# A change to a kernel

A Trainium2 kernel in Tile for eight cores. Each change is traced through the code before it is run; then its result is given, and at the end why.

## The inputs

From the reference program:

~~~python
D_MODEL = 2048
BATCH = 1
SEQ = 256
DEPTH = 2
N_MIXERS = 3
D_FF = 4 * D_MODEL
NORM_EPS = 1e-6
ROPE_THETA = 500000.0
ROPE_FRACTION = 4
NEG_INF = -1e30
NSA_HEAD_DIM = 128
NSA_HEADS = D_MODEL // NSA_HEAD_DIM
NSA_KV_GROUPS = 4
NSA_CMP_BLOCK = 32
NSA_CMP_STRIDE = 16
NSA_SEL_BLOCK = 64
NSA_TOP_N = 16
NSA_WINDOW = 512
NSA_WIN_BLOCK = 128
NSA_QUERY_CHUNK = 64
NSA_FORCE_BONUS = 1e4
NSA_IN = (NSA_HEADS + 6 * NSA_KV_GROUPS) * NSA_HEAD_DIM + 3 * NSA_HEADS
GLA_HEADS = 4
GLA_KEY_DIM = D_MODEL // 2 // GLA_HEADS
GLA_VAL_DIM = D_MODEL // GLA_HEADS
GLA_GATE_RANK = 16
GLA_TAU = 16.0
GLA_CHUNK = 64
GLA_IN = GLA_HEADS * (2 * GLA_KEY_DIM + 2 * GLA_VAL_DIM) + GLA_GATE_RANK
SWA_HEAD_DIM = 64
SWA_HEADS = D_MODEL // SWA_HEAD_DIM
SWA_KV_HEADS = 4
SWA_WINDOW = 128
SWA_BLOCK = 128
SWA_IN = (SWA_HEADS + 2 * SWA_KV_HEADS) * SWA_HEAD_DIM
N_A = (DEPTH + N_MIXERS - 1) // N_MIXERS
N_B = (DEPTH + N_MIXERS - 2) // N_MIXERS
N_C = DEPTH // N_MIXERS
def setup_float32(seed: int = 0) -> dict:
    key = jax.random.key(0)
    keys = iter(jax.random.split(key, 32))
    def normal(shape, scale):
        return scale * jax.random.normal(next(keys), shape, jnp.float32)
    def gain(shape):
        return jnp.ones(shape, jnp.float32) + normal(shape, 0.05)
    nd = NSA_HEAD_DIM
    return {
        "x": normal((BATCH, SEQ, D_MODEL), 1.0),
        "norm_mix": gain((DEPTH, D_MODEL)),
        "norm_mlp": gain((DEPTH, D_MODEL)),
        "mlp_w_up": normal((DEPTH, D_MODEL, D_FF), D_MODEL ** -0.5),
        "mlp_w_down": normal((DEPTH, D_FF, D_MODEL), D_FF ** -0.5),
        "nsa_w_in": normal((N_A, D_MODEL, NSA_IN), D_MODEL ** -0.5),
        "nsa_w_out": normal((N_A, NSA_HEADS * nd, D_MODEL), (NSA_HEADS * nd) ** -0.5),
        "nsa_q_norm": gain((N_A, nd)),
        "nsa_k_norm": gain((N_A, 3, nd)),
        "nsa_cmp_pe": normal((N_A, 2, NSA_CMP_BLOCK, nd), 0.1),
        "nsa_cmp_w1": normal((N_A, 2, NSA_CMP_BLOCK * nd, nd), (NSA_CMP_BLOCK * nd) ** -0.5),
        "nsa_cmp_w2": normal((N_A, 2, nd, nd), nd ** -0.5),
        "gla_w_in": normal((N_B, D_MODEL, GLA_IN), D_MODEL ** -0.5),
        "gla_w_gate_up": normal((N_B, GLA_GATE_RANK, GLA_HEADS * GLA_KEY_DIM), GLA_GATE_RANK ** -0.5),
        "gla_b_gate": normal((N_B, GLA_HEADS * GLA_KEY_DIM), 0.01),
        "gla_o_norm": gain((N_B, GLA_VAL_DIM)),
        "gla_w_out": normal((N_B, GLA_HEADS * GLA_VAL_DIM, D_MODEL), (GLA_HEADS * GLA_VAL_DIM) ** -0.5),
        "swa_w_in": normal((N_C, D_MODEL, SWA_IN), D_MODEL ** -0.5),
        "swa_w_out": normal((N_C, SWA_HEADS * SWA_HEAD_DIM, D_MODEL), (SWA_HEADS * SWA_HEAD_DIM) ** -0.5),
        "swa_q_norm": gain((N_C, SWA_HEAD_DIM)),
        "swa_k_norm": gain((N_C, SWA_HEAD_DIM)),
        "swa_sinks": normal((N_C, SWA_HEADS), 0.5),
    }
def setup_float32(seed=0):
    import zlib
    import numpy as np
    out = dict(_drawn_inputs(seed))
    spreads = {}
    factors = {'nsa_q_norm': 5.045, 'nsa_k_norm': 5.561, 'gla_b_gate': 8.0, 'gla_o_norm': 3.089}
    for name, (base, spread) in spreads.items():
        noise = np.random.default_rng([zlib.crc32(name.encode()), seed]).standard_normal(out[name].shape)
        drawn = base * np.exp(spread * noise) if base else spread * noise
        out[name] = __import__('jax').numpy.asarray(drawn.astype(out[name].dtype))
    for name, factor in factors.items():
        out[name] = (out[name] * factor).astype(out[name].dtype)
    return out
def setup_inputs():
    return {k: jnp.asarray(v).astype(jnp.bfloat16) for k, v in setup_float32(0).items()}
~~~

## The kernel

This version passes the check below. Parts that the changes do not touch are left out, as marked.

~~~python
from contextlib import ExitStack
import numpy as np
import ml_dtypes
import concourse.bass as bass
from concourse import mybir
bf = mybir.dt.bfloat16
f16 = mybir.dt.float16
f32 = mybir.dt.float32
i16 = mybir.dt.int16
AF = mybir.ActivationFunctionType
OP = mybir.AluOpType
AX = mybir.AxisListType
G = [list(range(8))]
D = 2048
EPS = 1e-6
RANKS = ("core_a", "core_b", "hbm")
def input_shard_spec():
    return {
        "norm_mlp": (None, RANKS),
        "mlp_w_up": (None, None, RANKS),
        "mlp_w_down": (None, RANKS, None),
        "nsa_w_out": (None, None, RANKS),
# ... lines 23 to 32 left out
    c16 = np.eye(128, dtype=np.float16)
# ... lines 34 to 40 left out
    c32 = np.zeros((32, 512 + 64), np.float32)
# ... lines 42 to 53 left out
def kernel(tc, ins, outs):
    nc = tc.nc
    V, A, PE, SP, PL = nc.vector, nc.scalar, nc.tensor, nc.sync, nc.gpsimd
    c16n, cbn, c32n = _consts()
    with ExitStack() as st:
# ... lines 59 to 62 left out
        OUTER = {"big8", "wch", "xres", "pay", "payx", "gsq", "dg", "bc1", "u", "rl", "ss", "r2", "rsq2", "wo", "prt"}
        def ps(dt=f32, tag="misc"):
            return psp.tile([128, 512 if dt == f32 else 1024], dt, tag=tag, bufs=5 if tag == "acc" else 3, name="ps" + tag)
        def S(shape, dt, tag=None, bufs=None):
            cnt[0] += 1
            kw = {}
            if tag:
                kw["tag"] = tag
            if bufs:
                kw["bufs"] = bufs
            pool = sb if tag in OUTER else cur[0]
            return pool.tile(shape, dt, name=f"s{cnt[0]}", **kw)
        def mm(out, l, r, start, stop, skip=False):
            return PE.matmul(out, l, r, start=start, stop=stop, skip_group_check=skip)
        flip = [0]
        def evac(out, in_):
            flip[0] ^= 1
            if flip[0]:
                V.tensor_copy(out, in_)
            else:
                A.activation(out, in_, AF.Copy)
        def behind(load, trig):
            tc.add_manual_dep(load.ins, trig.ins.name, mybir.DependencyInfo(mybir.DependencyClass.Sync, mybir.DependencyReason.DATA), reason="load turn")
        A.preload_act_table_set("natural_log_exp_and_others")
        pid = SP.partition_id()
        grp = pid // 2
        par = pid % 2
        slot = V.partition_id() // 2 * 2
        slot_a = A.partition_id() // 2 * 2
        xt = S([128, 2, D], bf, "big8", 2)
        CB = S([128, 416], bf)
        C16 = S([128, 128], f16)
        C32 = S([32, 576], f32)
        VG = S([16, 128], bf)
        VR = S([32, 128], bf)
        SP.dma_start(out=xt[:, 0, :], in_=ins["x"][0, 0:128, :])
        A.dma_start(out=CB[:], in_=nc.inline_tensor(cbn, name="cb")[:, :])
        A.dma_start(out=VG[:], in_=ins["norm_mix"][0, :].rearrange("(k p) -> k p", p=128))
        SP.dma_start(out=xt[:, 1, :], in_=ins["x"][0, 128:256, :])
        id16 = C16[:]
        idb, msk, cmk, tri = CB[:, :128], CB[:, 128:256], CB[:, 256:288], CB[:, 288:416]
        cosq, sinq = C32[:, 0:256], C32[:, 256:512]
        cosc, sinc = C32[:, 512:527], C32[:, 528:543]
        rotm = C32[:, 544:576]
        PL.memset(VR[:], 0.0)
        pe_t = S([16, 2, 128], bf)
        PL.dma_start(out=C32[:], in_=nc.inline_tensor(c32n, name="c32")[:, :])
        PL.dma_start(out=VR[22:23, :], in_=ins["nsa_q_norm"][0:1, :])
        PL.dma_start(out=VR[24:25, :], in_=ins["nsa_k_norm"][0, 0:1, :])
        PL.dma_start(out=pe_t[:], in_=ins["nsa_cmp_pe"][0, 0, :, :].rearrange("(h l) d -> l h d", h=2))
        PL.dma_start(out=C16[:], in_=nc.inline_tensor(c16n, name="c16")[:, :])
        PL.dma_start(out=VR[16:20, :], in_=ins["norm_mlp"][:, :].rearrange("l (a p) -> (l a) p", p=128))
        PL.dma_start(out=VR[27:29, :], in_=ins["gla_o_norm"][0, :].rearrange("(a p) -> a p", p=128))
        SP.dma_start(out=VR[23:24, :], in_=ins["nsa_k_norm"][0, bass.ds(par + 1, 1), :])
        SP.dma_start(out=VR[20:22, :], in_=ins["norm_mix"][1, bass.ds(pid * 256, 256)].rearrange("(a p) -> a p", p=128))
        xo = S([128, 2, 256], bf)
        onesb = S([128, 128], bf)
        onesm = S([128, 128], bf)
        ones32 = S([128, 256], f32)
# ... lines 122 to 124 left out
        vg = S([128, 16], f32)
        vf = S([128, 32], f32)
        GBh = [S([128, 8, 256], bf) for _ in range(2)]
        HX = [S([128, 8, 258], bf) for _ in range(2)]
        RS = [S([128, 8, 256], bf) for _ in range(2)]
        CM = S([128, 8, 32], bf)
        ES = [S([128, 8, 2], bf) for _ in range(2)]
# ... lines 132 to 138 left out
        def ld(out, in_, trig=None, depth=3):
            d = SP.dma_start(out=out, in_=in_)
            if len(recent) >= depth:
                behind(d, recent[-depth])
            if trig is not None:
                behind(d, trig)
            recent.append(d)
            return d
        nsa_pool = tc.sbuf_pool(name="nsa", bufs=1)
        cur[0] = nsa_pool.__enter__()
        wn = S([128, 16, 648], bf, "win", 1)
        w_in = ins["nsa_w_in"]
        def wload(dst, off, n):
            return ld(wn[:, :, dst:dst + n], w_in[0, :, bass.ds(off, n)].rearrange("(k p) c -> p k c", p=128))
# ... lines 153 to 156 left out
            ld(w1[i * 64:(i + 1) * 64, :, :], ins["nsa_cmp_w1"][0, 0, i * 2048:(i + 1) * 2048, :].rearrange("(l j e) c -> j l (e c)", j=64, e=2))
        w2 = S([128, 128], bf)
        ld(w2[:], ins["nsa_cmp_w2"][0, 0, :, :])
        wload(512, par * 1024 + grp * 128 + 3584, 128)
        wload(640, pid * 6 + 5120, 6)
        wload(128, pid * 256, 256)
        ld(xo[:], ins["x"][0, :, bass.ds(pid * 256, 256)].rearrange("(t p) c -> p t c", p=128))
        def mk(n):
            return [S([128, 4096], bf, "wch", 9) for _ in range(n)]
        def up_load(ws, l, i, trig=None):
            src = ins["mlp_w_up"][l, :, :].rearrange("(r a p) f -> a p r f", a=2, p=128)[i // 2]
            dst = ws[i][:].rearrange("p (r f) -> p r f", r=4)
            for j in (0, 2):
                ld(dst[:, j:j + 2, :], src[:, 4 * (i % 2) + j:4 * (i % 2) + j + 2, :], trig)
        def dn_load(ws, l, i, trig=None):
            for j in range(2):
                o = i * 256 + j * 128
                ld(ws[i][:, j * 2048:(j + 1) * 2048], ins["mlp_w_down"][l, o:o + 128, :], trig)
# ... lines 175 to 177 left out
                ld(dst[:, j:j + 8, :], s2[:, j:j + 8, :], trig)
        up1, dn1 = mk(4), mk(4)
        wo1 = S([128, 16, 256], bf, "wo", 1)
        with tc.collective(replica_groups=G, shared_outs=[t[:] for t in GBh + HX + RS + ES + [CM]], sems=24) as cc:
            semi = [0]
            def xchg(dst, src, kind="repeat"):
                s = cc.sems[semi[0]]
# ... lines 185 to 190 left out
            def rsqrt(out, in_, scale, n, bias=eps1):
                t = S([128, n], f32, f"rsq{n}", 2)
                A.activation(t[:], in_, AF.Ln, bias=bias, scale=scale)
                A.activation(out, t[:], AF.Exp, scale=-0.5)
            pvg = ps(bf)
            PE.transpose(pvg[:, :16], VG[:, :], idb[:16, :16])
            V.tensor_copy(vg[:], pvg[:, :16])
            ssq = S([128, 2, 2], f32)
            rs0 = S([128, 2], f32)
            h0 = S([128, 16, 256], f16, "big8", 2)
            dgx = S([128, 2, 128], f16)
            for t in range(2):
                junk = S([128, 2, 1024], bf, "prt", 2)
                A.activation(junk[:, 0, :], xt[:, t, :1024], AF.Square, accum_out=ssq[:, t, 0:1])
                V.scalar_tensor_tensor(junk[:, 1, :], xt[:, t, 1024:], 1.0, xt[:, t, 1024:], OP.mult, OP.mult, accum_out=ssq[:, t, 1:2])
                V.tensor_scalar(ssq[:, t, 1:2], ssq[:, t, 1:2], 1.0 / D, EPS, OP.mult, OP.add)
                rsqrt(rs0[:, t:t + 1], ssq[:, t, 0:1], 1.0 / D, 1, bias=ssq[:, t, 1:2])
                V.tensor_scalar(dgx[:, t, :], idb, rs0[:, t:t + 1], None, OP.mult)
                for kq in range(4):
                    p = ps(f32, "acc")
                    for i in range(4):
                        k = kq * 4 + i
                        mm(p[:, i * 128:(i + 1) * 128], xt[:, t, k * 128:(k + 1) * 128], dgx[:, t, :], True, True)
                    if kq == 1 or (kq == 3 and t == 0):
                        for i in range(4):
                            k = kq * 4 + i
                            A.activation(h0[:, k, t * 128:(t + 1) * 128], p[:, i * 128:(i + 1) * 128], AF.Copy, scale=vg[:, k:k + 1])
                    else:
                        k = kq * 4
                        V.tensor_tensor(h0[:, k:k + 4, t * 128:(t + 1) * 128], p[:].rearrange("p (i f) -> p i f", i=4), vg[:, k:k + 4].unsqueeze(2).to_broadcast([128, 4, 128]), OP.mult)
            pvr = ps(bf)
            PE.transpose(pvr[:, :32], VR[:, :], idb[:32, :32])
            V.tensor_copy(vf[:], pvr[:, :32])
# ... lines 224 to 234 left out
            def proj(p, i, w, c, hk, n=128):
                for k in range(16):
                    mm(p[:n, i * 256:(i + 1) * 256], w[:, k, c:c + n], hk(k), k == 0, k == 15)
            hk0 = lambda k: h0[:, k, :]
            def normrope(p, gain, out, n=256, cs=cosq, sn=sinq, m=1):
                w = m * n
                raw = S([128, 512], f32, "nr_raw", 1)
                V.tensor_scalar(raw[:, :w], p, gain, None, OP.mult)
                sq = S([128, 512], bf, "nr_sq", 1)
                A.activation(sq[:, :w], p, AF.Square)
                rot = ps()
                mm(rot[:32, :w], rotm, raw[:32, :w], True, True)
                ms = ps()
                mm(ms[:, :w], onesm[:], sq[:, :w], True, True)
                r = S([128, 512], f32, "nr_r", 1)
                A.activation(r[:, :w], ms[:, :w], AF.Ln, bias=eps1)
                A.activation(r[:, :w], r[:, :w], AF.Exp, scale=-0.5)
                t1 = S([32, 512], f32, "nr_t1", 1)
                v3 = lambda ap: ap.rearrange("p (m n) -> p m n", m=m)
                bc = lambda ap: ap.unsqueeze(1).to_broadcast([32, m, n])
                V.tensor_tensor(v3(raw[:32, :w]), v3(raw[:32, :w]), bc(cs), OP.mult)
                V.tensor_tensor(v3(t1[:, :w]), v3(rot[:32, :w]), bc(sn), OP.mult)
                V.tensor_tensor(raw[:32, :w], raw[:32, :w], t1[:, :w], OP.add)
                V.tensor_tensor(out[:, :w], raw[:, :w], r[:, :w], OP.mult)
            kown = S([128, 256], f16)
            pk = ps(f32, "acc")
            proj(pk, 0, wn, 0, hk0)
            normrope(pk[:, :256], vf[:, 23:24], kown)
            KV0, KV1 = RS[0], RS[1]
            xchg(KV0[:], kown[:])
            cAB = S([128, 2, 240], bf)
            pc = ps(f32, "acc")
# ... lines 267 to 269 left out
            pc = ps(f32, "acc")
# ... lines 271 to 296 left out
            V.memset(cmp_[:], 0.0)
            V.tensor_copy(cmp_[:, :15], pkc[:, :15])
            xchg(CM[:], cmp_[:].bitcast(bf))
            vown = S([128, 2, 128], bf)
            zg = S([128, 2, 2, 3], f32)
            for t in range(2):
                p = ps(f32, "acc")
# ... lines 304 to 306 left out
                A.activation(zg[:, t].rearrange("p h j -> p (h j)"), p[:, 128:134], AF.Exp, scale=-1.0)
            xchg(KV1[:], vown[:].rearrange("p t d -> p (t d)"))
            V.tensor_scalar(zg[:], zg[:], 1.0, None, OP.add)
            qT = S([128, 512], f16)
            pq = ps(f32, "acc")
            proj(pq, 0, wn, 128, hk0)
            proj(pq, 1, wn, 256, hk0)
            normrope(pq[:, :], vf[:, 22:23], qT, m=2)
            w2d(wo1, ins["nsa_w_out"][0, :, :])
            for i in range(4):
                up_load(up1, 0, i)
            for i in range(4):
                dn_load(dn1, 0, i)
            kT = S([128, 2, 256], f16)
            V.tensor_copy(kT[:], KV0[:].bitcast(f16)[:, bass.ds(slot, 2), :])
            cl = S([128, 2, 16], f32)
            V.tensor_copy(cl[:], CM[:].bitcast(f32)[:, bass.ds(slot, 2), :])
            kcT = S([128, 16], f16)
            normrope(cl[:, 0, :15], vf[:, 24:25], kcT, n=15, cs=cosc, sn=sinc)
            pvc = ps()
            PE.transpose(pvc[:15, :128], cl[:, 1, :15], id32)
            vc = S([16, 128], bf)
            V.tensor_copy(vc[:15, :], pvc[:15, :128])
            vw_ = S([128, 2, 2, 128], bf)
            A.activation(vw_[:].rearrange("p a t d -> p a (t d)"), KV1[:, bass.ds(slot_a, 2), :], AF.Copy)
            xres = [S([128, 256], f32, "xres", 4) for _ in range(2)]
            pxo = ps(bf)
            for t in range(2):
                for a in range(2):
                    PE.transpose(pxo[:, t * 256 + a * 128:t * 256 + (a + 1) * 128], xo[:, t, a * 128:(a + 1) * 128], idb)
            for t in range(2):
                V.tensor_copy(xres[t][:], pxo[:, t * 256:(t + 1) * 256])
            qs_ = lambda h, t: qT[:, h * 256 + t * 128:h * 256 + (t + 1) * 128]
            rsc = S([128, 2, 2], f32)
            P2c = S([128, 2, 2, 16], f16)
# ... lines 342 to 346 left out
                    mm(pcs[:, o:o + 15], idb, cmk[:, t * 16:t * 16 + 15], False, True)
            ngc = S([128, 4], f32)
            V.tensor_reduce(ngc[:], pcs[:, :64].rearrange("p (b c) -> p b c", c=16)[:, :, :15], AX.X, OP.max, negate=True)
            for h in range(2):
                for t in range(2):
                    o = (h * 2 + t) * 16
                    A.activation(P2c[:, h, t, :15], pcs[:, o:o + 15], AF.Exp, bias=ngc[:, h * 2 + t:h * 2 + t + 1], accum_out=rsc[:, t, h:h + 1])
            fc = S([128, 2, 2], f32)
            V.tensor_tensor(fc[:], rsc[:], zg[:, :, :, 0], OP.mult)
            V.reciprocal(fc[:], fc[:])
            V.tensor_scalar(fc[:, 0, :], fc[:, 0, :], hasc, None, OP.mult)
            pct = ps(f16)
            V.tensor_tensor(P2c[:, :, :, :15], P2c[:, :, :, :15], fc[:].rearrange("p t h -> p h t").unsqueeze(3).to_broadcast([128, 2, 2, 15]), OP.mult)
            for h in range(2):
                for t in range(2):
                    PE.transpose(pct[:15, (h * 2 + t) * 128:(h * 2 + t + 1) * 128], P2c[:, h, t, :15], id16)
            pcT = S([16, 512], f16)
            V.tensor_copy(pcT[:15, :], pct[:15, :512])
            def att0():
                p = ps(f32, "acc")
                for h in range(2):
# ... lines 368 to 373 left out
                P = S([128, 4, 128], f16)
                rsw = S([128, 2, 2], f32)
                for b in range(4):
                    A.activation(P[:, b, :], p[:, b * 128:(b + 1) * 128], AF.Exp, bias=ng[:, b:b + 1], accum_out=rsw[:, b // 2, b % 2:b % 2 + 1])
                fac = S([128, 2, 2], f32)
                V.tensor_tensor(fac[:], rsw[:], zg[:, 0, :, 1:3], OP.mult)
                V.reciprocal(fac[:], fac[:])
                V.tensor_tensor(P[:], P[:], fac[:].rearrange("p h a -> p (h a)").unsqueeze(2).to_broadcast([128, 4, 128]), OP.mult)
                pt = ps(f16, "acc")
                for b in range(4):
                    PE.transpose(pt[:, b * 128:(b + 1) * 128], P[:, b, :], id16)
                PT = S([128, 512], f16)
                V.tensor_copy(PT[:, :256], pt[:, :256])
                A.activation(PT[:, 256:], pt[:, 256:512], AF.Copy)
                po = ps()
                for h in range(2):
                    o = po[:, h * 128:(h + 1) * 128]
                    mm(o, vc[:15, :], pcT[:15, h * 256:h * 256 + 128], True, False)
                    for a in range(2):
                        mm(o, vw_[:, a, 0, :], PT[:, (h * 2 + a) * 128:(h * 2 + a + 1) * 128], False, a == 1)
                pay = S([128, 256], bf, "pay", 2)
                V.tensor_copy(pay[:], po[:, :256])
                return xchg(GBh[0][:], pay[:])
            def att1():
                ng = S([128, 2, 2], f32)
                P = S([128, 4, 256], f16)
                rsw = S([128, 2, 2], f32)
                for h in range(2):
                    p = ps(f32, "acc")
# ... lines 403 to 405 left out
                    V.tensor_reduce(ng[:, h, :], p[:].rearrange("p (a k) -> p a k", a=2), AX.X, OP.max, negate=True)
                    for a in range(2):
                        A.activation(P[:, h * 2 + a, :], p[:, a * 256:(a + 1) * 256], AF.Exp, bias=ng[:, h, a:a + 1], accum_out=rsw[:, h, a:a + 1])
                fac = S([128, 2, 2], f32)
                V.tensor_tensor(fac[:], rsw[:], zg[:, 1, :, 1:3], OP.mult)
                V.reciprocal(fac[:], fac[:])
                PT = S([128, 2, 512], f16)
                pt = ps(f16, "acc")
                po = ps()
                for h in range(2):
                    V.tensor_tensor(P[:, 2 * h:2 * h + 2, :], P[:, 2 * h:2 * h + 2, :], fac[:, h, :].unsqueeze(2).to_broadcast([128, 2, 256]), OP.mult)
                    for b in range(4):
                        PE.transpose(pt[:, h * 512 + b * 128:h * 512 + (b + 1) * 128], P[:, 2 * h + b // 2, (b % 2) * 128:(b % 2 + 1) * 128], id16)
                    V.tensor_copy(PT[:, h, :256], pt[:, h * 512:h * 512 + 256])
# ... lines 420 to 423 left out
                        mm(o, vw_[:, b // 2, b % 2, :], PT[:, h, b * 128:(b + 1) * 128], False, b == 3)
                pay = S([128, 256], bf, "pay", 2)
                V.tensor_copy(pay[:], po[:, :256])
                return xchg(GBh[1][:], pay[:])
            att0()
            att1()
            nsa_pool.__exit__(None, None, None)
            gla_pool = tc.sbuf_pool(name="gla", bufs=1, reuse_waits="tile")
            cur[0] = gla_pool.__enter__()
# ... lines 433 to 444 left out
                pp = ps(f32, "acc")
# ... lines 446 to 465 left out
                pp = [ps(f32, "acc") for _ in range(2)]
# ... lines 467 to 483 left out
                    p = ps(f32, "acc")
# ... lines 485 to 493 left out
                    p = ps(f32, "acc")
                    for k in range(8):
                        c = (k % 2) * 2048 + b * 512
                        mm(p[:], u[:, k, :], ws[k // 2][:, c:c + 512], k == 0, k == 7)
                    evac(part[:, 2 * b:2 * b + 2, :].rearrange("p a t -> p (a t)"), p[:])
                return xchg(RS[t][:], part[:], "rearrange")
            def total(t):
                p = ps()
                for r in range(8):
                    mm(p[:, :256], idb, RS[t][:, r, :], r == 0, r == 7)
# ... lines 504 to 507 left out
                V.tensor_tensor(v2(xn_[:]), v2(p[:, :256]), r2b[:].unsqueeze(1).to_broadcast([128, 2, 128]), OP.mult)
                V.tensor_tensor(xn_[:], xn_[:], xold[:], OP.add)
                return xn_
            man = st.enter_context(tc.manual_schedule(engines={mybir.EngineType.PE}))
            x1, x2, x3 = [None, None], [None, None], [None, None]
            x1[0], _ = outproj(0, wo1, GBh, xres[0], 16)
            g = up(up1, 0)
# ... lines 515 to 527 left out
            KD = [S([128, 2, 16, 32], bf) for _ in range(2)]
# ... lines 529 to 553 left out
            CL = 40.0 * 16.0
# ... lines 555 to 561 left out
            def gla(t):
                T = lambda tag, n=256: S([128, n], f32, f"g{tag}", 1)
# ... lines 564 to 566 left out
                bank1, bank2 = ps(f32, "acc"), ps(f32, "acc")
# ... lines 568 to 582 left out
                fm(t, bank1[:, 256:512], wgq, (0, 128))
                kq = T("kq", 512)
                V.tensor_tensor(kq[:].rearrange("p (b t) -> p b t", b=4), bank1[:].rearrange("p (b t) -> p b t", b=4), rgb[:].unsqueeze(1).to_broadcast([128, 4, 128]), OP.mult)
                c3 = cum[:].rearrange("p (b i) -> p b i", i=32)
                c4 = cum[:].rearrange("p (a b i) -> p a b i", a=2, i=32)
                b3 = lambda x_: x_[:].rearrange("p (b i) -> p b i", i=32)
                d2 = T("d2")
                V.tensor_tensor(b3(d2), c3, c3[:, :, 31:32].to_broadcast([128, 8, 32]), OP.subtract)
                A.activation(d2[:], d2[:], AF.Exp, scale=-1.0 / 16)
                d1 = T("d1")
                V.tensor_tensor(b3(d1), c3, c3[:, :, 15:16].to_broadcast([128, 8, 32]), OP.subtract)
# ... lines 594 to 604 left out
                F = S([128, 2, 4, nj], f32)
# ... lines 606 to 616 left out
                if t:
                    KA = S([128, 2, 16, 32], bf)
# ... lines 619 to 625 left out
                pr = ps(f32, "acc")
# ... lines 627 to 658 left out
                ess = S([128, 1], f32)
                V.tensor_copy(ess[:], pss[:, :1])
                xchg(ES[t][:], ess[:].bitcast(bf))
                pay = S([128, 256], bf, "pay", 2)
                V.tensor_tensor(pay[:], po[:, :256], gs[:], OP.mult)
                xchg(GBh[t][:], pay[:])
                yield
            def o_norm(t):
                sh = S([128, 4], f32)
                sg = ES[t][:].bitcast(f32).rearrange("p (h e) t -> p h (e t)", e=2)
                V.tensor_tensor(sh[:], sg[:, :, 0], sg[:, :, 1], OP.add)
                rh = S([128, 4], f32)
                rsqrt(rh[:], sh[:], 1.0 / 512, 4)
                dg = S([128, 4, 128], f32)
                V.tensor_tensor(dg[:], id32.unsqueeze(1).to_broadcast([128, 4, 128]), rh[:].unsqueeze(2).to_broadcast([128, 4, 128]), OP.mult)
                p = ps()
                mm(p[:], ones32[:, :128], dg[:].rearrange("p h t -> p (h t)"), True, True)
                rb = S([128, 4, 128], f32, "rb", 1)
                A.activation(rb[:].rearrange("p h t -> p (h t)"), p[:], AF.Copy)
                for hd in range(4):
                    gv = GBh[t][:, 2 * hd:2 * hd + 2, :].rearrange("p r (a t) -> p (r a) t", a=2)
                    (PL if hd == 3 else V).tensor_tensor(gv, gv, rb[:, hd, :].unsqueeze(1).to_broadcast([128, 4, 128]), OP.mult)
            etot = S([128, 2], f32)
            ga, gb = gla(0), gla(1)
            next(ga)
            next(ga)
            x2[1] = rs_sum(1, r2b1, x1[1])
            _, tx = x2[1], gather_h(x2[1], 20, 1)
            for i in range(1, 4):
                up_load(up2, 1, i, tx if i == 1 else None)
            for i in range(4):
                dn_load(dn2, 1, i)
            next(ga)
            next(ga)
            next(gb)
            next(ga)
            next(ga)
            next(gb)
            next(gb)
            next(gb)
            def x3t(x):
                p = ps()
                for a in range(2):
                    PE.transpose(p[:, a * 128:(a + 1) * 128], x[:, a * 128:(a + 1) * 128], id32)
                xt_ = S([128, 256], f32, "x3t", 2)
                V.tensor_copy(xt_[:], p[:, :256])
                return xt_
            def final(t, r2, x3T):
                p = total(t)
                pay = S([128, 256], bf, "pay", 2)
                V.scalar_tensor_tensor(pay[:], p[:, :256], r2[:, 0:1], x3T[:], OP.mult, OP.add)
                xchg(GBh[t][:], pay[:])
                SP.dma_start(out=outs[0][0, t * 128:(t + 1) * 128, :].rearrange("p (r f) -> p r f", r=8), in_=GBh[t][:])
            o_norm(0)
            x3[0], _ = outproj(0, wo2, GBh, x2[0], 18)
            next(gb)
            next(gb)
            g = up(up2, 0)
            next(g)
            o_norm(1)
            x3[1], _ = outproj(1, wo2, GBh, x2[1], 18)
            u0 = next(g)
            r20 = next(g)
# ... lines 722 to 725 left out
            u1 = next(g)
            r21 = next(g)
            xT1 = x3t(x3[1])
            final(0, r20, xT0)
            down_tok(dn2, u1, 1)
            final(1, r21, xT1)
            gla_pool.__exit__(None, None, None)
~~~

## The check

Each version is built for the chip and then run in the instruction-level simulator with its race detector on. The run must end, and the outputs must be finite and agree with the reference within bounds. A version can fail by a data race, a semaphore race, a deadlock, NaN or inf, wrong values, a read of memory that it has not written, or a refusal by the build. The simulator fills memory that was never written with NaN and refuses most reads of bytes that still belong to an earlier tile. Tile gives a tile its slot at its first write; tiles of one tag take their slots in the order in which the code first writes them, while other ready work may be reordered; a deadlock over slots is found when the kernel is built. The race detector takes semaphore waits and drains, with what follows from them, as order. Queue order serves between TensorE's matmuls and transposes, except in the row-tile case below; on another engine it does not order a compute instruction's write after an earlier compute instruction's read, whatever the distance. It also counts as data races, when nothing orders them, two engines on one PSUM bank and 32-partition quadrant, reads included; two matmuls from different row tiles of one tiling mode into one bank and quadrant; and two Pool instructions in which different Q7 cores both read or both write the same 16 partitions, the cores being counted from each operand's start partition. A wait on an engine's compute instruction covers its earlier compute instructions. Most reads of SBUF or PSUM bytes last written under another tensor's name are refused, padding included.

## Change 1, to the kernel above

~~~diff
--- before.py
+++ after.py
@@ -98,21 +98,21 @@
         SP.dma_start(out=xt[:, 0, :], in_=ins["x"][0, 0:128, :])
         A.dma_start(out=CB[:], in_=nc.inline_tensor(cbn, name="cb")[:, :])
         A.dma_start(out=VG[:], in_=ins["norm_mix"][0, :].rearrange("(k p) -> k p", p=128))
+        A.dma_start(out=C32[:], in_=nc.inline_tensor(c32n, name="c32")[:, :])
+        A.dma_start(out=C16[:], in_=nc.inline_tensor(c16n, name="c16")[:, :])
         SP.dma_start(out=xt[:, 1, :], in_=ins["x"][0, 128:256, :])
         id16 = C16[:]
         idb, msk, cmk, tri = CB[:, :128], CB[:, 128:256], CB[:, 256:288], CB[:, 288:416]
         cosq, sinq = C32[:, 0:256], C32[:, 256:512]
         cosc, sinc = C32[:, 512:527], C32[:, 528:543]
         rotm = C32[:, 544:576]
-        PL.memset(VR[:], 0.0)
+        V.memset(VR[:], 0.0)
         pe_t = S([16, 2, 128], bf)
-        PL.dma_start(out=C32[:], in_=nc.inline_tensor(c32n, name="c32")[:, :])
         PL.dma_start(out=VR[22:23, :], in_=ins["nsa_q_norm"][0:1, :])
         PL.dma_start(out=VR[24:25, :], in_=ins["nsa_k_norm"][0, 0:1, :])
-        PL.dma_start(out=pe_t[:], in_=ins["nsa_cmp_pe"][0, 0, :, :].rearrange("(h l) d -> l h d", h=2))
-        PL.dma_start(out=C16[:], in_=nc.inline_tensor(c16n, name="c16")[:, :])
         PL.dma_start(out=VR[16:20, :], in_=ins["norm_mlp"][:, :].rearrange("l (a p) -> (l a) p", p=128))
         PL.dma_start(out=VR[27:29, :], in_=ins["gla_o_norm"][0, :].rearrange("(a p) -> a p", p=128))
+        PL.dma_start(out=pe_t[:], in_=ins["nsa_cmp_pe"][0, 0, :, :].rearrange("(h l) d -> l h d", h=2))
         SP.dma_start(out=VR[23:24, :], in_=ins["nsa_k_norm"][0, bass.ds(par + 1, 1), :])
         SP.dma_start(out=VR[20:22, :], in_=ins["norm_mix"][1, bass.ds(pid * 256, 256)].rearrange("(a p) -> a p", p=128))
         xo = S([128, 2, 256], bf)
@@ -157,9 +157,9 @@
             ld(w1[i * 64:(i + 1) * 64, :, :], ins["nsa_cmp_w1"][0, 0, i * 2048:(i + 1) * 2048, :].rearrange("(l j e) c -> j l (e c)", j=64, e=2))
         w2 = S([128, 128], bf)
         ld(w2[:], ins["nsa_cmp_w2"][0, 0, :, :])
+        wload(128, pid * 256, 256)
         wload(512, par * 1024 + grp * 128 + 3584, 128)
         wload(640, pid * 6 + 5120, 6)
-        wload(128, pid * 256, 256)
         ld(xo[:], ins["x"][0, :, bass.ds(pid * 256, 256)].rearrange("(t p) c -> p t c", p=128))
         def mk(n):
             return [S([128, 4096], bf, "wch", 9) for _ in range(n)]
@@ -178,7 +178,8 @@
                 ld(dst[:, j:j + 8, :], s2[:, j:j + 8, :], trig)
         up1, dn1 = mk(4), mk(4)
         wo1 = S([128, 16, 256], bf, "wo", 1)
-        with tc.collective(replica_groups=G, shared_outs=[t[:] for t in GBh + HX + RS + ES + [CM]], sems=24) as cc:
+        RSl, GBl = [[b[:].rearrange("p r f -> p (r f)")[:, h * 1024:(h + 1) * 1024].rearrange("p (r f) -> p r f", r=8) for h in range(2)] for b in (RS[1], GBh[1])]
+        with tc.collective(replica_groups=G, shared_outs=[t[:] for t in GBh + HX + RS + ES + [CM]], sems=32) as cc:
             semi = [0]
             def xchg(dst, src, kind="repeat"):
                 s = cc.sems[semi[0]]
@@ -192,32 +193,47 @@
                 t = S([128, n], f32, f"rsq{n}", 2)
                 A.activation(t[:], in_, AF.Ln, bias=bias, scale=scale)
                 A.activation(out, t[:], AF.Exp, scale=-0.5)
-            pvg = ps(bf)
-            PE.transpose(pvg[:, :16], VG[:, :], idb[:16, :16])
-            V.tensor_copy(vg[:], pvg[:, :16])
+            st.enter_context(tc.manual_schedule(engines={mybir.EngineType.PE, mybir.EngineType.Activation, mybir.EngineType.DVE}))
             ssq = S([128, 2, 2], f32)
             rs0 = S([128, 2], f32)
             h0 = S([128, 16, 256], f16, "big8", 2)
             dgx = S([128, 2, 128], f16)
-            for t in range(2):
+            def x_stat(t):
                 junk = S([128, 2, 1024], bf, "prt", 2)
                 A.activation(junk[:, 0, :], xt[:, t, :1024], AF.Square, accum_out=ssq[:, t, 0:1])
                 V.scalar_tensor_tensor(junk[:, 1, :], xt[:, t, 1024:], 1.0, xt[:, t, 1024:], OP.mult, OP.mult, accum_out=ssq[:, t, 1:2])
                 V.tensor_scalar(ssq[:, t, 1:2], ssq[:, t, 1:2], 1.0 / D, EPS, OP.mult, OP.add)
+            def x_rstd(t):
                 rsqrt(rs0[:, t:t + 1], ssq[:, t, 0:1], 1.0 / D, 1, bias=ssq[:, t, 1:2])
                 V.tensor_scalar(dgx[:, t, :], idb, rs0[:, t:t + 1], None, OP.mult)
-                for kq in range(4):
-                    p = ps(f32, "acc")
-                    for i in range(4):
-                        k = kq * 4 + i
-                        mm(p[:, i * 128:(i + 1) * 128], xt[:, t, k * 128:(k + 1) * 128], dgx[:, t, :], True, True)
-                    if kq == 1 or (kq == 3 and t == 0):
-                        for i in range(4):
-                            k = kq * 4 + i
-                            A.activation(h0[:, k, t * 128:(t + 1) * 128], p[:, i * 128:(i + 1) * 128], AF.Copy, scale=vg[:, k:k + 1])
-                    else:
-                        k = kq * 4
-                        V.tensor_tensor(h0[:, k:k + 4, t * 128:(t + 1) * 128], p[:].rearrange("p (i f) -> p i f", i=4), vg[:, k:k + 4].unsqueeze(2).to_broadcast([128, 4, 128]), OP.mult)
+            def x_mm(t, kq):
+                p = ps(f32, "acc")
+                for i in range(4):
+                    k = kq * 4 + i
+                    mm(p[:, i * 128:(i + 1) * 128], xt[:, t, k * 128:(k + 1) * 128], dgx[:, t, :], True, True)
+                return p
+            def x_out(t, kq, p, act):
+                k0 = kq * 4
+                if act:
+                    for k in range(k0, k0 + 4):
+                        A.activation(h0[:, k, t * 128:(t + 1) * 128], p[:, (k - k0) * 128:(k - k0 + 1) * 128], AF.Copy, scale=vg[:, k:k + 1])
+                else:
+                    V.tensor_tensor(h0[:, k0:k0 + 4, t * 128:(t + 1) * 128], p[:].rearrange("p (i f) -> p i f", i=4), vg[:, k0:k0 + 4].unsqueeze(2).to_broadcast([128, 4, 128]), OP.mult)
+            x_stat(0)
+            x_rstd(0)
+            pvg = ps(bf)
+            PE.transpose(pvg[:, :16], VG[:, :], idb[:16, :16])
+            V.tensor_copy(vg[:], pvg[:, :16])
+            pp = [x_mm(0, kq) for kq in range(4)]
+            x_out(0, 0, pp[0], False)
+            x_stat(1)
+            x_out(0, 1, pp[1], True)
+            x_rstd(1)
+            x_out(0, 3, pp[3], True)
+            x_out(0, 2, pp[2], False)
+            pp = [x_mm(1, kq) for kq in range(4)]
+            for kq in range(4):
+                x_out(1, kq, pp[kq], kq == 1)
             pvr = ps(bf)
             PE.transpose(pvr[:, :32], VR[:, :], idb[:32, :32])
             V.tensor_copy(vf[:], pvr[:, :32])
@@ -238,28 +254,32 @@
             hk0 = lambda k: h0[:, k, :]
             def normrope(p, gain, out, n=256, cs=cosq, sn=sinq, m=1):
                 w = m * n
-                raw = S([128, 512], f32, "nr_raw", 1)
+                v3 = lambda ap: ap.rearrange("p (m n) -> p m n", m=m)
+                bc = lambda ap: ap.unsqueeze(1).to_broadcast([32, m, n])
+                raw = S([128, 512], f32, "nr_raw", 1) if w > 16 else S([128, 16], f32)
                 V.tensor_scalar(raw[:, :w], p, gain, None, OP.mult)
-                sq = S([128, 512], bf, "nr_sq", 1)
+                sq = S([128, 512], bf, "nr_sq", 1) if w > 16 else S([128, 16], bf)
                 A.activation(sq[:, :w], p, AF.Square)
+                t2 = S([32, 512], f32, "nr_t2", 1) if w > 16 else S([32, 16], f32)
+                (PL if w == 512 else V).tensor_tensor(v3(t2[:, :w]), v3(raw[:32, :w]), bc(cs), OP.mult)
+                yield
                 rot = ps()
                 mm(rot[:32, :w], rotm, raw[:32, :w], True, True)
                 ms = ps()
                 mm(ms[:, :w], onesm[:], sq[:, :w], True, True)
-                r = S([128, 512], f32, "nr_r", 1)
+                r = S([128, 512], f32, "nr_r", 1) if w > 16 else S([128, 16], f32)
                 A.activation(r[:, :w], ms[:, :w], AF.Ln, bias=eps1)
                 A.activation(r[:, :w], r[:, :w], AF.Exp, scale=-0.5)
-                t1 = S([32, 512], f32, "nr_t1", 1)
-                v3 = lambda ap: ap.rearrange("p (m n) -> p m n", m=m)
-                bc = lambda ap: ap.unsqueeze(1).to_broadcast([32, m, n])
-                V.tensor_tensor(v3(raw[:32, :w]), v3(raw[:32, :w]), bc(cs), OP.mult)
+                t1 = S([32, 512], f32, "nr_t1", 1) if w > 16 else S([32, 16], f32)
                 V.tensor_tensor(v3(t1[:, :w]), v3(rot[:32, :w]), bc(sn), OP.mult)
-                V.tensor_tensor(raw[:32, :w], raw[:32, :w], t1[:, :w], OP.add)
+                V.tensor_tensor(raw[:32, :w], t2[:, :w], t1[:, :w], OP.add)
                 V.tensor_tensor(out[:, :w], raw[:, :w], r[:, :w], OP.mult)
+                yield
             kown = S([128, 256], f16)
             pk = ps(f32, "acc")
             proj(pk, 0, wn, 0, hk0)
-            normrope(pk[:, :256], vf[:, 23:24], kown)
+            for _ in normrope(pk[:, :256], vf[:, 23:24], kown):
+                pass
             KV0, KV1 = RS[0], RS[1]
             xchg(KV0[:], kown[:])
             cAB = S([128, 2, 240], bf)
@@ -297,6 +317,25 @@
             V.memset(cmp_[:], 0.0)
             V.tensor_copy(cmp_[:, :15], pkc[:, :15])
             xchg(CM[:], cmp_[:].bitcast(bf))
+            kT = S([128, 2, 256], f16)
+            V.tensor_copy(kT[:], KV0[:].bitcast(f16)[:, bass.ds(slot, 2), :])
+            qT = S([128, 512], f16)
+            pq = ps(f32, "acc")
+            proj(pq, 0, wn, 128, hk0)
+            proj(pq, 1, wn, 256, hk0)
+            cl = S([128, 2, 16], f32)
+            V.tensor_copy(cl[:], CM[:].bitcast(f32)[:, bass.ds(slot, 2), :])
+            kcT = S([128, 16], f16)
+            n1 = normrope(cl[:, 0, :15], vf[:, 24:25], kcT, n=15, cs=cosc, sn=sinc)
+            n2 = normrope(pq[:, :], vf[:, 22:23], qT, m=2)
+            next(n1)
+            next(n2)
+            next(n1)
+            next(n2)
+            pvc = ps()
+            PE.transpose(pvc[:15, :128], cl[:, 1, :15], id32)
+            vc = S([16, 128], bf)
+            V.tensor_copy(vc[:15, :], pvc[:15, :128])
             vown = S([128, 2, 128], bf)
             zg = S([128, 2, 2, 3], f32)
             for t in range(2):
@@ -307,35 +346,11 @@
                 A.activation(zg[:, t].rearrange("p h j -> p (h j)"), p[:, 128:134], AF.Exp, scale=-1.0)
             xchg(KV1[:], vown[:].rearrange("p t d -> p (t d)"))
             V.tensor_scalar(zg[:], zg[:], 1.0, None, OP.add)
-            qT = S([128, 512], f16)
-            pq = ps(f32, "acc")
-            proj(pq, 0, wn, 128, hk0)
-            proj(pq, 1, wn, 256, hk0)
-            normrope(pq[:, :], vf[:, 22:23], qT, m=2)
             w2d(wo1, ins["nsa_w_out"][0, :, :])
             for i in range(4):
                 up_load(up1, 0, i)
             for i in range(4):
                 dn_load(dn1, 0, i)
-            kT = S([128, 2, 256], f16)
-            V.tensor_copy(kT[:], KV0[:].bitcast(f16)[:, bass.ds(slot, 2), :])
-            cl = S([128, 2, 16], f32)
-            V.tensor_copy(cl[:], CM[:].bitcast(f32)[:, bass.ds(slot, 2), :])
-            kcT = S([128, 16], f16)
-            normrope(cl[:, 0, :15], vf[:, 24:25], kcT, n=15, cs=cosc, sn=sinc)
-            pvc = ps()
-            PE.transpose(pvc[:15, :128], cl[:, 1, :15], id32)
-            vc = S([16, 128], bf)
-            V.tensor_copy(vc[:15, :], pvc[:15, :128])
-            vw_ = S([128, 2, 2, 128], bf)
-            A.activation(vw_[:].rearrange("p a t d -> p a (t d)"), KV1[:, bass.ds(slot_a, 2), :], AF.Copy)
-            xres = [S([128, 256], f32, "xres", 4) for _ in range(2)]
-            pxo = ps(bf)
-            for t in range(2):
-                for a in range(2):
-                    PE.transpose(pxo[:, t * 256 + a * 128:t * 256 + (a + 1) * 128], xo[:, t, a * 128:(a + 1) * 128], idb)
-            for t in range(2):
-                V.tensor_copy(xres[t][:], pxo[:, t * 256:(t + 1) * 256])
             qs_ = lambda h, t: qT[:, h * 256 + t * 128:h * 256 + (t + 1) * 128]
             rsc = S([128, 2, 2], f32)
             P2c = S([128, 2, 2, 16], f16)
@@ -347,21 +362,23 @@
                     mm(pcs[:, o:o + 15], idb, cmk[:, t * 16:t * 16 + 15], False, True)
             ngc = S([128, 4], f32)
             V.tensor_reduce(ngc[:], pcs[:, :64].rearrange("p (b c) -> p b c", c=16)[:, :, :15], AX.X, OP.max, negate=True)
-            for h in range(2):
-                for t in range(2):
-                    o = (h * 2 + t) * 16
-                    A.activation(P2c[:, h, t, :15], pcs[:, o:o + 15], AF.Exp, bias=ngc[:, h * 2 + t:h * 2 + t + 1], accum_out=rsc[:, t, h:h + 1])
-            fc = S([128, 2, 2], f32)
-            V.tensor_tensor(fc[:], rsc[:], zg[:, :, :, 0], OP.mult)
-            V.reciprocal(fc[:], fc[:])
-            V.tensor_scalar(fc[:, 0, :], fc[:, 0, :], hasc, None, OP.mult)
-            pct = ps(f16)
-            V.tensor_tensor(P2c[:, :, :, :15], P2c[:, :, :, :15], fc[:].rearrange("p t h -> p h t").unsqueeze(3).to_broadcast([128, 2, 2, 15]), OP.mult)
-            for h in range(2):
-                for t in range(2):
-                    PE.transpose(pct[:15, (h * 2 + t) * 128:(h * 2 + t + 1) * 128], P2c[:, h, t, :15], id16)
-            pcT = S([16, 512], f16)
-            V.tensor_copy(pcT[:15, :], pct[:15, :512])
+            sc_ = S([128, 4, 15], f32)
+            V.tensor_tensor(sc_[:], pcs[:, :64].rearrange("p (b c) -> p b c", c=16)[:, :, :15], ngc[:].unsqueeze(2).to_broadcast([128, 4, 15]), OP.add)
+            A.activation(P2c[:].rearrange("p h t c -> p (h t) c")[:, :, :15], sc_[:], AF.Exp)
+            V.tensor_reduce(rsc[:].rearrange("p t h -> p h t"), P2c[:, :, :, :15], AX.X, OP.add)
+            def cmp_rest():
+                fc = S([128, 2, 2], f32)
+                V.tensor_tensor(fc[:], rsc[:], zg[:, :, :, 0], OP.mult)
+                V.reciprocal(fc[:], fc[:])
+                V.tensor_scalar(fc[:, 0, :], fc[:, 0, :], hasc, None, OP.mult)
+                pct = ps(f16)
+                V.tensor_tensor(P2c[:, :, :, :15], P2c[:, :, :, :15], fc[:].rearrange("p t h -> p h t").unsqueeze(3).to_broadcast([128, 2, 2, 15]), OP.mult)
+                for h in range(2):
+                    for t in range(2):
+                        PE.transpose(pct[:15, (h * 2 + t) * 128:(h * 2 + t + 1) * 128], P2c[:, h, t, :15], id16)
+                pcT = S([16, 512], f16)
+                V.tensor_copy(pcT[:15, :], pct[:15, :512])
+                return pcT
             def att0():
                 p = ps(f32, "acc")
                 for h in range(2):
@@ -375,16 +392,19 @@
                 rsw = S([128, 2, 2], f32)
                 for b in range(4):
                     A.activation(P[:, b, :], p[:, b * 128:(b + 1) * 128], AF.Exp, bias=ng[:, b:b + 1], accum_out=rsw[:, b // 2, b % 2:b % 2 + 1])
+                yield
                 fac = S([128, 2, 2], f32)
                 V.tensor_tensor(fac[:], rsw[:], zg[:, 0, :, 1:3], OP.mult)
                 V.reciprocal(fac[:], fac[:])
-                V.tensor_tensor(P[:], P[:], fac[:].rearrange("p h a -> p (h a)").unsqueeze(2).to_broadcast([128, 4, 128]), OP.mult)
+                for b in range(4):
+                    V.tensor_scalar(P[:, b, :], P[:, b, :], fac[:, b // 2, b % 2:b % 2 + 1], None, OP.mult)
                 pt = ps(f16, "acc")
                 for b in range(4):
                     PE.transpose(pt[:, b * 128:(b + 1) * 128], P[:, b, :], id16)
                 PT = S([128, 512], f16)
                 V.tensor_copy(PT[:, :256], pt[:, :256])
                 A.activation(PT[:, 256:], pt[:, 256:512], AF.Copy)
+                yield
                 po = ps()
                 for h in range(2):
                     o = po[:, h * 128:(h + 1) * 128]
@@ -393,7 +413,8 @@
                         mm(o, vw_[:, a, 0, :], PT[:, (h * 2 + a) * 128:(h * 2 + a + 1) * 128], False, a == 1)
                 pay = S([128, 256], bf, "pay", 2)
                 V.tensor_copy(pay[:], po[:, :256])
-                return xchg(GBh[0][:], pay[:])
+                xchg(GBh[0][:], pay[:])
+                yield
             def att1():
                 ng = S([128, 2, 2], f32)
                 P = S([128, 4, 256], f16)
@@ -406,6 +427,7 @@
                     V.tensor_reduce(ng[:, h, :], p[:].rearrange("p (a k) -> p a k", a=2), AX.X, OP.max, negate=True)
                     for a in range(2):
                         A.activation(P[:, h * 2 + a, :], p[:, a * 256:(a + 1) * 256], AF.Exp, bias=ng[:, h, a:a + 1], accum_out=rsw[:, h, a:a + 1])
+                yield
                 fac = S([128, 2, 2], f32)
                 V.tensor_tensor(fac[:], rsw[:], zg[:, 1, :, 1:3], OP.mult)
                 V.reciprocal(fac[:], fac[:])
@@ -413,7 +435,8 @@
                 pt = ps(f16, "acc")
                 po = ps()
                 for h in range(2):
-                    V.tensor_tensor(P[:, 2 * h:2 * h + 2, :], P[:, 2 * h:2 * h + 2, :], fac[:, h, :].unsqueeze(2).to_broadcast([128, 2, 256]), OP.mult)
+                    for a in range(2):
+                        V.tensor_scalar(P[:, 2 * h + a, :], P[:, 2 * h + a, :], fac[:, h, a:a + 1], None, OP.mult)
                     for b in range(4):
                         PE.transpose(pt[:, h * 512 + b * 128:h * 512 + (b + 1) * 128], P[:, 2 * h + b // 2, (b % 2) * 128:(b % 2 + 1) * 128], id16)
                     V.tensor_copy(PT[:, h, :256], pt[:, h * 512:h * 512 + 256])
@@ -424,9 +447,24 @@
                         mm(o, vw_[:, b // 2, b % 2, :], PT[:, h, b * 128:(b + 1) * 128], False, b == 3)
                 pay = S([128, 256], bf, "pay", 2)
                 V.tensor_copy(pay[:], po[:, :256])
-                return xchg(GBh[1][:], pay[:])
-            att0()
-            att1()
+                xchg(GBh[1][:], pay[:])
+                yield
+            a0, a1 = att0(), att1()
+            next(a0)
+            pcT = cmp_rest()
+            next(a0)
+            next(a1)
+            vw_ = S([128, 2, 2, 128], bf)
+            A.activation(vw_[:].rearrange("p a t d -> p a (t d)"), KV1[:, bass.ds(slot_a, 2), :], AF.Copy)
+            next(a0)
+            next(a1)
+            xres = [S([128, 256], f32, "xres", 4) for _ in range(2)]
+            pxo = ps(bf)
+            for t in range(2):
+                for a in range(2):
+                    PE.transpose(pxo[:, t * 256 + a * 128:t * 256 + (a + 1) * 128], xo[:, t, a * 128:(a + 1) * 128], idb)
+            for t in range(2):
+                V.tensor_copy(xres[t][:], pxo[:, t * 256:(t + 1) * 256])
             nsa_pool.__exit__(None, None, None)
             gla_pool = tc.sbuf_pool(name="gla", bufs=1, reuse_waits="tile")
             cur[0] = gla_pool.__enter__()
@@ -497,6 +535,15 @@
                         mm(p[:], u[:, k, :], ws[k // 2][:, c:c + 512], k == 0, k == 7)
                     evac(part[:, 2 * b:2 * b + 2, :].rearrange("p a t -> p (a t)"), p[:])
                 return xchg(RS[t][:], part[:], "rearrange")
+            def down_last(ws, u, fh):
+                part = S([128, 8, 128], bf, "prt", 2)
+                for b in range(2):
+                    p = ps(f32, "acc")
+                    for k in range(8):
+                        c = (k % 2) * 2048 + b * 1024
+                        mm(p[:], u[:, k, :], ws[k // 2][:, c:c + 1024].rearrange("p (r h f) -> p h r f", r=4, h=2)[:, fh], k == 0, k == 7)
+                    evac(part[:, 4 * b:4 * b + 4, :].rearrange("p a t -> p (a t)"), p[:])
+                return xchg(RSl[fh], part[:], "rearrange")
             def total(t):
                 p = ps()
                 for r in range(8):
@@ -508,7 +555,6 @@
                 V.tensor_tensor(v2(xn_[:]), v2(p[:, :256]), r2b[:].unsqueeze(1).to_broadcast([128, 2, 128]), OP.mult)
                 V.tensor_tensor(xn_[:], xn_[:], xold[:], OP.add)
                 return xn_
-            man = st.enter_context(tc.manual_schedule(engines={mybir.EngineType.PE}))
             x1, x2, x3 = [None, None], [None, None], [None, None]
             x1[0], _ = outproj(0, wo1, GBh, xres[0], 16)
             g = up(up1, 0)
@@ -583,11 +629,12 @@
                 fm(t, bank1[:, 256:512], wgq, (0, 128))
                 kq = T("kq", 512)
                 V.tensor_tensor(kq[:].rearrange("p (b t) -> p b t", b=4), bank1[:].rearrange("p (b t) -> p b t", b=4), rgb[:].unsqueeze(1).to_broadcast([128, 4, 128]), OP.mult)
+                yield
                 c3 = cum[:].rearrange("p (b i) -> p b i", i=32)
                 c4 = cum[:].rearrange("p (a b i) -> p a b i", a=2, i=32)
                 b3 = lambda x_: x_[:].rearrange("p (b i) -> p b i", i=32)
                 d2 = T("d2")
-                V.tensor_tensor(b3(d2), c3, c3[:, :, 31:32].to_broadcast([128, 8, 32]), OP.subtract)
+                PL.tensor_tensor(b3(d2), c3, c3[:, :, 31:32].to_broadcast([128, 8, 32]), OP.subtract)
                 A.activation(d2[:], d2[:], AF.Exp, scale=-1.0 / 16)
                 d1 = T("d1")
                 V.tensor_tensor(b3(d1), c3, c3[:, :, 15:16].to_broadcast([128, 8, 32]), OP.subtract)
@@ -659,41 +706,39 @@
                 ess = S([128, 1], f32)
                 V.tensor_copy(ess[:], pss[:, :1])
                 xchg(ES[t][:], ess[:].bitcast(bf))
+                og = T("og")
+                V.tensor_tensor(og[:], po[:, :256], gs[:], OP.mult)
+                yield
+                sh = S([128, 1], f32)
+                sg = S([128, 2], f32)
+                V.tensor_copy(sg[:], ES[t][:].bitcast(f32)[:, bass.ds(slot, 2), 0])
+                V.tensor_tensor(sh[:], sg[:, 0:1], sg[:, 1:2], OP.add)
+                rh = S([128, 1], f32)
+                rsqrt(rh[:], sh[:], 1.0 / 512, 1)
+                rb = bcast(rh[:])
                 pay = S([128, 256], bf, "pay", 2)
-                V.tensor_tensor(pay[:], po[:, :256], gs[:], OP.mult)
+                V.tensor_tensor(v2(pay[:]), v2(og[:]), rb[:].unsqueeze(1).to_broadcast([128, 2, 128]), OP.mult)
                 xchg(GBh[t][:], pay[:])
                 yield
-            def o_norm(t):
-                sh = S([128, 4], f32)
-                sg = ES[t][:].bitcast(f32).rearrange("p (h e) t -> p h (e t)", e=2)
-                V.tensor_tensor(sh[:], sg[:, :, 0], sg[:, :, 1], OP.add)
-                rh = S([128, 4], f32)
-                rsqrt(rh[:], sh[:], 1.0 / 512, 4)
-                dg = S([128, 4, 128], f32)
-                V.tensor_tensor(dg[:], id32.unsqueeze(1).to_broadcast([128, 4, 128]), rh[:].unsqueeze(2).to_broadcast([128, 4, 128]), OP.mult)
-                p = ps()
-                mm(p[:], ones32[:, :128], dg[:].rearrange("p h t -> p (h t)"), True, True)
-                rb = S([128, 4, 128], f32, "rb", 1)
-                A.activation(rb[:].rearrange("p h t -> p (h t)"), p[:], AF.Copy)
-                for hd in range(4):
-                    gv = GBh[t][:, 2 * hd:2 * hd + 2, :].rearrange("p r (a t) -> p (r a) t", a=2)
-                    (PL if hd == 3 else V).tensor_tensor(gv, gv, rb[:, hd, :].unsqueeze(1).to_broadcast([128, 4, 128]), OP.mult)
             etot = S([128, 2], f32)
             ga, gb = gla(0), gla(1)
             next(ga)
             next(ga)
             x2[1] = rs_sum(1, r2b1, x1[1])
-            _, tx = x2[1], gather_h(x2[1], 20, 1)
+            tx = gather_h(x2[1], 20, 1)
             for i in range(1, 4):
                 up_load(up2, 1, i, tx if i == 1 else None)
             for i in range(4):
                 dn_load(dn2, 1, i)
             next(ga)
             next(ga)
+            next(ga)
             next(gb)
             next(ga)
+            next(gb)
             next(ga)
             next(gb)
+            next(ga)
             next(gb)
             next(gb)
             def x3t(x):
@@ -709,13 +754,12 @@
                 V.scalar_tensor_tensor(pay[:], p[:, :256], r2[:, 0:1], x3T[:], OP.mult, OP.add)
                 xchg(GBh[t][:], pay[:])
                 SP.dma_start(out=outs[0][0, t * 128:(t + 1) * 128, :].rearrange("p (r f) -> p r f", r=8), in_=GBh[t][:])
-            o_norm(0)
             x3[0], _ = outproj(0, wo2, GBh, x2[0], 18)
+            next(gb)
             next(gb)
             next(gb)
             g = up(up2, 0)
             next(g)
-            o_norm(1)
             x3[1], _ = outproj(1, wo2, GBh, x2[1], 18)
             u0 = next(g)
             r20 = next(g)
@@ -726,7 +770,15 @@
             u1 = next(g)
             r21 = next(g)
             xT1 = x3t(x3[1])
+            down_last(dn2, u1, 0)
             final(0, r20, xT0)
-            down_tok(dn2, u1, 1)
-            final(1, r21, xT1)
+            down_last(dn2, u1, 1)
+            for fh in range(2):
+                p = ps()
+                for r in range(8):
+                    mm(p[:, :128], idb, RSl[fh][:, r, :], r == 0, r == 7)
+                pay = S([128, 128], bf, "payl", 2)
+                V.scalar_tensor_tensor(pay[:], p[:, :128], r21[:, 0:1], xT1[:, fh * 128:(fh + 1) * 128], OP.mult, OP.add)
+                xchg(GBl[fh], pay[:])
+                SP.dma_start(out=outs[0][0, 128:256, :].rearrange("p (r h f) -> p h r f", r=8, h=2)[:, fh], in_=GBl[fh])
             gla_pool.__exit__(None, None, None)
~~~

### Trace

1. Hunks in order.
 - Constant loads: C32 and C16 move to the `A` queue, the `VR` memset moves to `V`, and `pe_t` goes last.
 - `wload(128, …)` comes before the two small slices of `wn`.
 - `RSl`, `GBl` are half views of `RS[1]`, `GBh[1]`; sems go from 24 to 32.
 - Manual order now covers PE, Activation and DVE, from the start. The x norm splits into `x_stat`, `x_rstd`, `x_mm`, `x_out` (tags acc, prt, big8).
 - `normrope` becomes a generator with `nr_t2`, and with small untagged tiles when w is at most 16.
 - kT, qT, cl, kcT and vc move before vown; vw_ and xres move later.
 - The compressed softmax becomes one Exp plus a reduce, then `cmp_rest`.
 - `att0` and `att1` become generators.
 - `down_last` and a split last output (`payl`) are added.
 - `gla` gains two yields, a Pool subtract, `og`, and the norm before the gather; `o_norm` goes.

2. Constant loads. `VR` is zeroed by `V.memset(VR[:], 0.0)` and its rows are then overwritten by PL and SP DMAs. The memset precedes them in the code and the tile is tracked, so each DMA waits for it. C32, C16 and `pe_t` are each written whole, by one DMA, before any use. The `wn` slices 128:384, 512:640 and 640:646 are disjoint, and only their turn changes. No byte loses its writer.

3. x norm under fixed order: can the acc slots (5) lock? `pp = [x_mm(0, kq) for kq in range(4)]` takes four banks. All four are read by `x_out(0, …)` before the next list in code. For t=1, kq=0 takes the fifth bank; kq=1 needs one of the four banks of t=0 released, and the reader of pp[0], `x_out(0, 0, …)`, comes earlier in V order. `A` runs Square(1), x_out(0,1), x_rstd(1), x_out(0,3), none needing a t=1 bank. `vg` is copied before `x_out(0,0)`. `junk` has two buffers for two uses. Every wait points backward in the code.

4. n1 has w=15, so all its SBUF tiles are untagged; n2 has w=512 and uses the nr_ tags. First stages: n1 writes raw, sq and t2 on V and A; n2 puts t2 on PL. Pool operands there are `t2[:, :w]`, `raw[:32, :w]` and cosq, all in SBUF at partition 0, so the PSUM ban does not bite. Second stages: n1 takes two misc banks, n2 takes the third and then waits for any misc bank to be released, such as n1's rot, whose reader (`t1` multiply) is already issued. `raw[:32]` is overwritten by V only after Pool's t2 read, which Tile tracks as a write after read. Algebra: raw·cos + rot·sin, then times r, as before. Each generator gets two `next`, and each ends on its second yield, so all the work is issued.

5. Compressed softmax. `sc_` takes pcs (PSUM) plus ngc (SBUF): one PSUM input, which the Trainium skill allows on VectorE. Exp writes P2c viewed as (h t) c, columns 0:15. The reduce gives [p, h, t] into rsc viewed "p t h -> p h t", in f32. Blocks in pcs are at (h*2+t)*16, the same order. ngc index b = h*2+t agrees. Column 15 of P2c is never read: the multiply and the transposes take :15.

6. Attention closures. Is `pcT` or `vw_` read before assignment? `next(a0)` runs to the yield after the Exps; then `pcT = cmp_rest()`; the second stage of a0 only makes P and PT; `vw_` is assigned before the third. a1's second stage is after `vw_` as well. Three yields with three calls, two yields with two calls. att1's hidden lines 420 to 423 sit in that second stage, so pcT exists there too. `fac[:, b // 2, b % 2:…]` is a [128,1] f32 scalar; b = h*2+a as in the old broadcast.
 zg is complete before cmp_rest. Closed by the call order.

7. Late read of KV1 = RS[1]: could a peer overwrite it first? The next writers are layer 0's down-projection exchanges into RS[1]. Those need the gathered GBh, to which this core contributes only after its `po` matmuls, which use vw_. The dependency chain through GBh orders it.

8. gla counts. The old driver calls ga 2+2+2 = 6 times and gb 1+3+2 = 6. Two new yields make 8. New ga: 2+3+1+1+1 = 8. New gb: 1+1+1+2 = 5 before outproj(0), then 3, total 8. GBh[0] is gathered at ga8, before `x3[0], _ = outproj(0, …)`; GBh[1] at gb8, before outproj(1). The counts agree.

9. Single-slot tags across ga and gb with V and A in written order. The order is ga1-5, gb1, ga6, gb2, ga7, gb3, ga8, gb4, gb5, then gb6-8. `og` is written at ga7, read at ga8, written again at gb7: no lock. gb stage i follows ga stage i+4, so only a one-buffer tile living more than four stages could lock. `gs` is read at stage 7; its tag and its write are in left-out lines, so this cannot be settled and stays as a risk. kq and cum are consumed shortly after the new yield as far as printed. The Pool subtract reads a 256-wide `cum` view and writes `d2` from `T`, an SBUF tile; cum's own allocation is not printed.

10. Norm before the gather. Old: sg summed cores 2h and 2h+1, scaled by 1/512, and multiplied GBh's blocks 2h, 2h+1. New: `ES[t]` in f32 is [128,8,1]; `bass.ds(slot, 2)` picks this core's pair, with slot = id//2*2 on V, whose instruction reads it. rh is [128,1] by token; bcast (left out) is used like other [128,128] row broadcasts. The scale then multiplies og per token. Every element gets the factor it had, with one bf16 rounding fewer.

11. `down_last`. For b=0, fh=0, k=0: c=0, 1024 columns viewed r=4, h=2, f=128, giving [128,4,128], 512 moving elements into one bank, the limit in the Trainium skill. For b=1, k=7, c=2048+1024, ending at 4096, the edge of the tile. Column r*256+h*128+f is rank r, half h; part[:, 4b:4b+4, :] holds ranks 4b to 4b+3. The moving operand has three dims while `p[:]` has two, with equal counts; the printed lines do not settle a builder shape check.

12. Last output. RSl[0] and RSl[1] are bytes 0:2048 and 2048:4096 of each RS[1] partition, so the halves do not overlap. Their sum is [128 tokens,128], scaled by `r21[:, 0:1]`, plus xT1's matching half. The output view "p (r h f) -> p h r f"[:, fh] gives [p,8,128], matching GBl[fh]. May a peer write GBh[1] while outproj(1) still reads it here? A peer sends GBl only after receiving this core's RSl part, which depends on u1 and hence on that outproj. `payl` has two slots for two uses.

13. Semaphores. The change adds one RS exchange and one GBh exchange. Old use fitted 24, so at most 26 are needed against 32; each exchange indexes a fresh entry as printed. The hidden body of xchg takes the rest.

14. Weighing. No printed line shows a race, an unwritten read or a wrong factor. Remaining exposure: a slot lock in the left-out gla tiles now that V and A are held in order, and builder handling of the half views. The riskiest new access is the peers' write into `GBl[0]` over GBh[1], closed by the wait on RSl[0], which needs every core's outproj(1). The forecast is that the version passes.

Verdict before the run: it passes the check (chance of passing: 70 in 100).

### Result

The version passed the check.

## Why change 1 passed

A near version deadlocked:

~~~text
concourse.bass_interp.DeadlockException: Deadlock detected!
Core 0, ins I-671, BassTilePoolBoundary (release boundary of pool nsa) from kernel.py::469 deadlocked waiting for instruction I-2433, InstMatmult from kernel.py::76 to complete in instruction I-671
Core 0, ins I-671, BassTilePoolBoundary (release boundary of pool nsa) from kernel.py::469 deadlocked waiting for instruction I-2434, InstMatmult from kernel.py::76 to complete in instruction I-671
Core 0, ins I-671, BassTilePoolBoundary (release boundary of pool nsa) from kernel.py::469 deadlocked waiting for instruction I-2412, InstRemoteDMABroadcastHostgenTriggerAnt from kernel.py::189 to complete in instruction I-671
[cut]
~~~

From that version to this one:

~~~diff
--- before.py
+++ after.py
@@ -179,7 +179,6 @@
         up1, dn1 = mk(4), mk(4)
         wo1 = S([128, 16, 256], bf, "wo", 1)
-        RSl_, GBl_ = [[S([128, 8, 128], bf) for _ in range(2)] for _ in range(2)]
-        RSl, GBl = [t[:] for t in RSl_], [t[:] for t in GBl_]
-        with tc.collective(replica_groups=G, shared_outs=[t[:] for t in GBh + HX + RS + ES + RSl_ + GBl_ + [CM]], sems=32) as cc:
+        RSl, GBl = [[b[:].rearrange("p r f -> p (r f)")[:, h * 1024:(h + 1) * 1024].rearrange("p (r f) -> p r f", r=8) for h in range(2)] for b in (RS[1], GBh[1])]
+        with tc.collective(replica_groups=G, shared_outs=[t[:] for t in GBh + HX + RS + ES + [CM]], sems=32) as cc:
             semi = [0]
             def xchg(dst, src, kind="repeat"):
~~~

The place that could break is where the two half buffers of the last exchange live. `S` takes `pool = sb if tag in OUTER else cur[0]`, and at that line `cur[0]` is already `nsa_pool`. The near version's untagged `S([128, 8, 128], bf)` tiles `RSl_` and `GBl_` therefore sat in nsa, although `down_last` and the final sums use them at the end.

`nsa_pool.__exit__` must wait for every user of its tiles. The message shows this: the release boundary of pool nsa, I-671, waits for matmults I-2433 and I-2434 and for broadcast I-2412. These are likely the last sums over `RSl_` and one of the late `xchg` sends; the message does not name tiles. That late work depends on the GLA phase, whose pool is opened after nsa with `reuse_waits="tile"`; a gla tile on the bytes of `RSl_` or `GBl_` has to wait for their late users, and this likely closes the cycle.

The passing line makes `RSl` and `GBl` views of `RS[1]` and `GBh[1]`, created before `nsa_pool.__enter__()`, so the last exchange no longer uses an nsa tile after the exit. The rule comes from the code's pool choice and the message.

The reuse of `GBh[1]` is also ordered: a peer finishes a `RSl` sum only with this core's part, which needs `u1`, hence this core's earlier reads of `GBh[1]`.

On a chip. No chip run of this version is shown, and a pass in the simulator leaves that open.

The trace in hindsight. Step 12 carried the forecast: the halves are bytes 0:2048 and 2048:4096 of a 4096-byte row, and the peers' writes into `GBl` follow this core's use of `GBh[1]`. Step 8's counts of 8 and 8, and step 13's bound of 26 exchanges against 32, recount correctly.

The trace never asked which pool held the buffers, which is what the near version got wrong. The run settles, for builder and simulator, step 9's doubt about `gs` and other one-slot gla tiles, and step 11's doubt about the three-dim moving operand. Steps 9, 10 and 13 leaned on left-out lines (gla, bcast, xchg).

To carry over. When a change adds a buffer through a helper that picks the currently open pool, compare the buffer's last use with that pool's exit; a use in the phase that follows the exit can make the release wait on work that cannot start.
